# Dense feed-forward: gate/up weight halves regrouped by contraction rows, with loads, splits and matmuls changed to match

A Trainium2 kernel in raw Bass, reviewed for correctness before it was run.

## The reference

~~~python
import math
import jax, jax.numpy as jnp
from jax import lax
import numpy as np
D_MODEL = 1024
BATCH = 1
SEQ = 256
DEPTH = 2
N_HEADS = 8
HEAD_DIM = 64
V_HEAD_DIM = 2 * HEAD_DIM
ATTN_QK_W = N_HEADS * 2 * HEAD_DIM
ATTN_V_W = N_HEADS * V_HEAD_DIM
Q_BLOCK = 128
CONV_W = 1024
CONV_K = 3
NUM_BUCKETS = 32
MAX_DISTANCE = 128
FF_DENSE = 2816
N_EXPERTS = 8
TOP_K = 2
FF_EXPERT = 3584
RMS_EPS = 1e-6
IN_W = 2 * ATTN_QK_W + ATTN_V_W + 3 * CONV_W + 2 * D_MODEL
N_DENSE_LAYERS = (DEPTH + 1) // 2
N_MOE_LAYERS = DEPTH // 2
kernel_name = "hybrid_diffattn_shortconv_moe_trunk"
def lambda_init_fn(layer_idx):
    return 0.8 - 0.6 * math.exp(-0.3 * layer_idx)
def rmsnorm(x, g):
    xf = x.astype(jnp.float32)
    y = xf * lax.rsqrt(jnp.mean(xf * xf, axis=-1, keepdims=True) + RMS_EPS)
    return (y * g.astype(jnp.float32)).astype(x.dtype)
def t5_causal_bucket(dist):
    max_exact = NUM_BUCKETS // 2
    is_small = dist < max_exact
    d = jnp.maximum(dist, 1).astype(jnp.float32)
    large = max_exact + (jnp.log(d / max_exact) / math.log(MAX_DISTANCE / max_exact)
                         * (NUM_BUCKETS - max_exact)).astype(jnp.int32)
    large = jnp.minimum(large, NUM_BUCKETS - 1)
    return jnp.where(is_small, dist, large)
def diff_attention(q, k, v, bias_dist, lam, lam_init, subln_g):
    B, S = q.shape[0], q.shape[1]
    nblk = S // Q_BLOCK
    scale = HEAD_DIM ** -0.5
    qb = q.reshape(B, nblk, Q_BLOCK, N_HEADS, 2, HEAD_DIM).swapaxes(0, 1)
    kf = k.astype(jnp.float32)
    vf = v.astype(jnp.float32)
    kpos = jnp.arange(S, dtype=jnp.int32)
    g = subln_g.astype(jnp.float32) * (1.0 - lam_init)
    def one_block(args):
        blk, qblk = args
        qpos = blk * Q_BLOCK + jnp.arange(Q_BLOCK, dtype=jnp.int32)
        dist = qpos[:, None] - kpos[None, :]
        bias = bias_dist[:, jnp.maximum(dist, 0)]
        s = jnp.einsum('bqhmd,bkhmd->bhmqk', qblk.astype(jnp.float32) * scale, kf)
        s = s + bias[None, :, None]
        s = jnp.where(dist >= 0, s, -jnp.inf)
        p = jax.nn.softmax(s, axis=-1)
        w = p[:, :, 0] - lam * p[:, :, 1]
        o = jnp.einsum('bhqk,bkhe->bqhe', w, vf)
        o = o * lax.rsqrt(jnp.mean(o * o, axis=-1, keepdims=True) + RMS_EPS) * g
        return o
    out = lax.map(one_block, (jnp.arange(nblk, dtype=jnp.int32), qb))
    return out.swapaxes(0, 1).reshape(B, S, ATTN_V_W).astype(q.dtype)
def short_gated_conv(h, gate_b, gate_c, conv_w):
    u = gate_c * h
    up = jnp.pad(u, ((0, 0), (CONV_K - 1, 0), (0, 0)))
    S = h.shape[1]
    y = conv_w[0] * up[:, 0:S] + conv_w[1] * up[:, 1:S + 1] + conv_w[2] * up[:, 2:S + 2]
    return gate_b * y
def swiglu(h, w_gu, w_down):
    gu = h @ w_gu
    g, u = jnp.split(gu, 2, axis=-1)
    return (jax.nn.silu(g) * u) @ w_down
def moe_swiglu(h, router_w, w_gu, w_down):
    B, S, D = h.shape
    xf = h.reshape(B * S, D)
    logits = (xf @ router_w).astype(jnp.float32)
    top_v, top_i = lax.top_k(logits, TOP_K)
    gates = jax.nn.softmax(top_v, axis=-1)
    cw = jnp.sum(jax.nn.one_hot(top_i, N_EXPERTS, dtype=jnp.float32) * gates[..., None], axis=1)
    cw = cw.astype(h.dtype)
    out = jnp.zeros_like(xf)
    for e in range(N_EXPERTS):
        out = out + cw[:, e:e + 1] * swiglu(xf, w_gu[e], w_down[e])
    return out.reshape(B, S, D)
def setup_inputs(seed: int = 0) -> dict:
    key = jax.random.key(seed)
    ks = jax.random.split(key, 17)
    f32 = jnp.float32
    nrm = lambda k, shape, s: (jax.random.normal(k, shape, f32) * s)
    x = jax.random.normal(ks[0], (BATCH, SEQ, D_MODEL), f32)
    rel_bias = nrm(ks[1], (NUM_BUCKETS, N_HEADS), 0.5)
    mix_norm_g = 1.0 + nrm(ks[2], (DEPTH, D_MODEL), 0.02)
    w_in = nrm(ks[3], (DEPTH, D_MODEL, IN_W), D_MODEL ** -0.5)
    lam_qk = nrm(ks[4], (DEPTH, 4, HEAD_DIM), 0.1)
    subln_g = 1.0 + nrm(ks[5], (DEPTH, V_HEAD_DIM), 0.02)
    conv_w = nrm(ks[6], (DEPTH, CONV_K, CONV_W), CONV_K ** -0.5)
    w_o_attn = nrm(ks[7], (DEPTH, ATTN_V_W, D_MODEL), ATTN_V_W ** -0.5)
    w_o_conv = nrm(ks[8], (DEPTH, CONV_W, D_MODEL), CONV_W ** -0.5)
    w_o = nrm(ks[9], (DEPTH, D_MODEL, D_MODEL), D_MODEL ** -0.5)
    ffn_norm_g = 1.0 + nrm(ks[10], (DEPTH, D_MODEL), 0.02)
    dense_w_gate_up = nrm(ks[11], (N_DENSE_LAYERS, D_MODEL, 2 * FF_DENSE), D_MODEL ** -0.5)
    dense_w_down = nrm(ks[12], (N_DENSE_LAYERS, FF_DENSE, D_MODEL), FF_DENSE ** -0.5)
    router_w = nrm(ks[13], (N_MOE_LAYERS, D_MODEL, N_EXPERTS), D_MODEL ** -0.5)
    expert_w_gate_up = nrm(ks[14], (N_MOE_LAYERS, N_EXPERTS, D_MODEL, 2 * FF_EXPERT), D_MODEL ** -0.5)
    expert_w_down = nrm(ks[15], (N_MOE_LAYERS, N_EXPERTS, FF_EXPERT, D_MODEL), FF_EXPERT ** -0.5)
    final_norm_g = 1.0 + nrm(ks[16], (D_MODEL,), 0.02)
    return {"x": x, "rel_bias": rel_bias, "mix_norm_g": mix_norm_g, "w_in": w_in,
            "lam_qk": lam_qk, "subln_g": subln_g, "conv_w": conv_w,
            "w_o_attn": w_o_attn, "w_o_conv": w_o_conv, "w_o": w_o,
            "ffn_norm_g": ffn_norm_g, "dense_w_gate_up": dense_w_gate_up,
            "dense_w_down": dense_w_down, "router_w": router_w,
            "expert_w_gate_up": expert_w_gate_up, "expert_w_down": expert_w_down,
            "final_norm_g": final_norm_g}
def reference(x, rel_bias, mix_norm_g, w_in, lam_qk, subln_g, conv_w, w_o_attn, w_o_conv, w_o,
              ffn_norm_g, dense_w_gate_up, dense_w_down, router_w, expert_w_gate_up,
              expert_w_down, final_norm_g):
    B, S, D = x.shape
    dists = jnp.arange(S, dtype=jnp.int32)
    bias_dist = rel_bias.astype(jnp.float32)[t5_causal_bucket(dists)].T
    offs = np.cumsum([ATTN_QK_W, ATTN_QK_W, ATTN_V_W, CONV_W, CONV_W, CONV_W, D_MODEL]).tolist()
    for l in range(DEPTH):
        h = rmsnorm(x, mix_norm_g[l])
        z = h @ w_in[l]
        q, k, v, ch, cb, cc, ga, gc = jnp.split(z, offs, axis=-1)
        q = q.reshape(B, S, N_HEADS, 2, HEAD_DIM)
        k = k.reshape(B, S, N_HEADS, 2, HEAD_DIM)
        v = v.reshape(B, S, N_HEADS, V_HEAD_DIM)
        lq = lam_qk[l].astype(jnp.float32)
        lam_init = lambda_init_fn(l)
        lam = jnp.exp(jnp.sum(lq[0] * lq[1])) - jnp.exp(jnp.sum(lq[2] * lq[3])) + lam_init
        a = diff_attention(q, k, v, bias_dist, lam, lam_init, subln_g[l])
        c = short_gated_conv(ch, cb, cc, conv_w[l])
        merged = jax.nn.sigmoid(ga) * (a @ w_o_attn[l]) + jax.nn.sigmoid(gc) * (c @ w_o_conv[l])
        x = x + merged @ w_o[l]
        h = rmsnorm(x, ffn_norm_g[l])
        if l % 2 == 0:
            f = swiglu(h, dense_w_gate_up[l // 2], dense_w_down[l // 2])
        else:
            f = moe_swiglu(h, router_w[l // 2], expert_w_gate_up[l // 2], expert_w_down[l // 2])
        x = x + f
    return rmsnorm(x, final_norm_g)
_drawn_inputs = setup_inputs
def setup_inputs(seed=0):
    import zlib
    import numpy as np
    out = dict(_drawn_inputs(seed))
    spreads = {}
    factors = {}
    for name, (base, spread) in spreads.items():
        noise = np.random.default_rng([zlib.crc32(name.encode()), seed]).standard_normal(out[name].shape)
        drawn = base * np.exp(spread * noise) if base else spread * noise
        out[name] = __import__('jax').numpy.asarray(drawn.astype(out[name].dtype))
    for name, factor in factors.items():
        out[name] = (out[name] * factor).astype(out[name].dtype)
    return out
~~~

## The kernel before

This version passed the check below.

Parts that the change does not touch are left out, as marked.

~~~python
import math
from contextlib import ExitStack
import concourse.bass as bass
from concourse import mybir
P = 128
F32 = mybir.dt.float32
F32R = mybir.dt.float32r
I32 = mybir.dt.int32
ALU = mybir.AluOpType
ACT = mybir.ActivationFunctionType
AX = mybir.AxisListType.X
D = 1024
SEQ = 256
TT = SEQ // P
KC = D // P
HEADS = 8
HD = 64
NBUCKETS = 32
EPS = 1e-6
DEPTH = 2
FF = 2816
FE = 3584
EXPERTS = 8
CHUNK = 512
HALF = 2048
RAW = 6
SPLIT = 3
FFW = 256
FSTEPS = FF // FFW
MSTEPS = FE // CHUNK
SLOTS = 3
COLS = EXPERTS + SLOTS + 1
LINE = 384
BIG = 1e30
MIX_HALVES = 44
DENSE_HALVES = 3 * FSTEPS
BLOCK_HALVES = 6 * MSTEPS
CYCLES = BLOCK_HALVES // RAW
# ... lines 39 to 41 left out
UNIT = [("q", 0), ("k", 0), ("v", 0), ("q", 1), ("k", 1), ("v", 1), ("ch", 0), ("cc", 0), ("cb", 0),
        ("ch", 1), ("cc", 1), ("cb", 1), ("ga", 0), ("ga", 1), ("gc", 0), ("gc", 1),
        ("conv", 0), ("conv", 1), ("attn", 0), ("attn", 1), ("wo", 0), ("wo", 1)]
UNITS = len(UNIT)
W_IN_COL = {"q": 0, "k": D, "v": 2 * D, "ch": 3 * D, "cb": 4 * D, "cc": 5 * D, "ga": 6 * D, "gc": 7 * D}
S_CONV, S_ATTN, S_WO = (2 * UNIT.index((kind, 0)) for kind in ("conv", "attn", "wo"))
# ... lines 48 to 66 left out
JOBS = mixer_jobs()
JOB_BANKS = {"scores": (4, 5), "turn_w": (6,), "values": (7,), "turn_a": (6,),
             "turn_qk": (4, 5), "turn_u": (4, 5), "turn_b": (4, 5), "turn_m": (6, 7)}
TURNS_OF_ROWS = ("turn_qk", "turn_u", "turn_b")
# ... lines 71 to 80 left out
BANK_AT, JOB_BEFORE, BANK_USES, LAST_JOB = count_bank_uses()
ROW_UNITS = [("q", 0), ("k", 0), ("q", 1), ("k", 1), ("cb", 0), ("cb", 1)]
ACT_ROWS = {(layer, u): 2 * (6 * layer + i + 1) for layer in range(DEPTH) for i, u in enumerate(ROW_UNITS)}
NORM_AT = {0: 0, 1: MIX_HALVES, 2: MIX0[1], 3: MOE0}
NORM_BANK = {0: 0, 1: 4, 2: 0, 3: 4}
X_ADDS = {1: 4, 2: 8, 3: 12}
def lambda_init(layer):
    return 0.8 - 0.6 * math.exp(-0.3 * layer)
def build(nc, x, rel_bias, mix_norm_g, w_in, lam_qk, subln_g, conv_w, w_o_attn, w_o_conv, w_o,
          ffn_norm_g, dense_gu, dense_down, router_w, expert_gu, expert_down, final_norm_g,
          bucket_of, out):
    lines = nc.dram_tensor("bias_lines", (HEADS, P, LINE), F32, kind="Internal").ap()
    with ExitStack() as ctx:
        def sb(name, shape, dt=F32):
            return ctx.enter_context(nc.sbuf_tensor(name, shape, dt))
        def sem(name):
            return ctx.enter_context(nc.semaphore(name))
# ... lines 98 to 100 left out
        X = sb("X", [P, TT, D])
# ... lines 102 to 139 left out
        head_nwi = sb("head_nwi", [P, 2], I32)
        rtr = sb("rtr", [P, KC * EXPERTS])
        rtr_parts = sb("rtr_parts", [P, KC, 2, EXPERTS], F32R)
        logits = sb("logits", [P, TT, EXPERTS])
        beats = sb("beats", [P, TT, EXPERTS, EXPERTS])
        ties = sb("ties", [P, TT, EXPERTS, EXPERTS])
        earlier = sb("earlier", [P, EXPERTS, EXPERTS])
        rank = sb("rank", [P, TT, EXPERTS])
        chosen = sb("chosen", [P, 2, TT, EXPERTS])
# ... lines 149 to 168 left out
        bank = [ctx.enter_context(nc.psum_tensor(f"bank{b}", [P, CHUNK], F32)) for b in range(8)]
# ... lines 170 to 184 left out
        bucket = prob[0:NBUCKETS + 1, 0, :]
        lam_flat = k_buf[:, 0:DEPTH * 4 * HD]
        lamq = lam_flat.rearrange("p (l i d) -> p l i d", l=DEPTH, i=4)
        ffT_hi, ffT_lo = cT_hi[:, 0:CHUNK], cT_lo[:, 0:CHUNK]
        y_hi, y_lo = cT_hi[:, CHUNK:CHUNK + D], cT_lo[:, CHUNK:CHUNK + D]
        pick_r = cT_hi[:, 1536:1792].rearrange("p (t j) -> p t j", t=TT)
        spread_r = cT_hi[:, 1792:2048].rearrange("p (t j) -> p t j", t=TT)
        pick = prob[:, 0, 0:256].rearrange("p (t j) -> p t j", t=TT)
        xg_hi, xg_lo = hT_hi[:, 0:D], hT_lo[:, 0:D]
        hr_hi, hr_lo = tok_d(aT_hi), tok_d(aT_lo)
        x_in = [sem(f"x_in{t}") for t in range(TT)]
        relb_in, bucket_in, lam_in, sub_in, conv_in, rtr_in, gain_in = (
            sem(n) for n in ("relb_in", "bucket_in", "lam_in", "sub_in", "conv_in", "rtr_in", "gain_in"))
        line_out, bias_in, out_sent = sem("line_out"), sem("bias_in"), sem("out_sent")
        landed = [sem(f"landed{i}") for i in range(RAW)]
        early_in = {MOE0 + i: sem(f"early_in{i}") for i in range(RAW // 2, RAW)}
        hi_ready, lo_ready, half_used = sem("hi_ready"), sem("lo_ready"), sem("half_used")
        bank_full = {b: sem(f"bank_full{b}") for b in (4, 5, 6, 7)}
        const_ready = sem("const_ready")
        conv_ps, conv_sb = sem("conv_ps"), sem("conv_sb")
        sum_ps = sem("sum_ps")
        line_ps, line_sb, relb_ready = sem("line_ps"), sem("line_sb"), sem("relb_ready")
        gsub_ready, scaled = sem("gsub_ready"), sem("scaled")
        lam_sums, lam_exp = sem("lam_sums"), sem("lam_exp")
        dve_step = sem("dve_step")
        pool_step = sem("pool_step")
        x_new = sem("x_new")
        ss_ready, hrow_ready, norm_ps = sem("ss_ready"), sem("hrow_ready"), sem("norm_ps")
        hT_hi_ready, hT_lo_ready = sem("hT_hi_ready"), sem("hT_lo_ready")
        act_rows, dve_rows = sem("act_rows"), sem("dve_rows")
        qk_ready, v_ready, ch_ready = sem("qk_ready"), sem("v_ready"), sem("ch_ready")
# ... lines 216 to 228 left out
        route_ready, moe_init = sem("route_ready"), sem("moe_init")
        e_silu, e_rows, e_turn, e_hi, e_lo = sem("e_silu"), sem("e_rows"), sem("e_turn"), sem("e_hi"), sem("e_lo")
        y_hi_ready, y_lo_ready, scatter_ps, x_add = sem("y_hi_ready"), sem("y_lo_ready"), sem("scatter_ps"), sem("x_add")
        pick_r_ready, pick_ready = sem("pick_r_ready"), sem("pick_ready")
        spread_ps, spread_ready = sem("spread_ps"), sem("spread_ready")
        gather_ps, xg_act, xg_dve = sem("gather_ps"), sem("xg_act"), sem("xg_dve")
        col_ready, moe_step = sem("col_ready"), sem("moe_step")
        early_raw = {MOE0 + RAW // 2: v_buf[:, :],
                     MOE0 + RAW // 2 + 1: bias[:, :, :].rearrange("p h j -> p (h j)")[:, 0:HALF],
                     MOE0 + RAW // 2 + 2: k_buf[:, :]}
        def load_half(sp, n, src, cyc=0, slot_free=False):
            if n >= RAW and not slot_free:
                sp.wait_ge(lo_ready, n - RAW + 1 + RAW * cyc)
            dst = w_raw[:, n % RAW, :]
            sp.dma_start(dst.rearrange("p (a b) -> p a b", a=src.shape[1]), src).then_inc(landed[n % RAW], 16)
        def load_early(sp, n, src):
            sp.wait_ge(lo_ready, n - RAW + 1)
            sp.sem_inc(landed[n % RAW], 16)
            dst = early_raw[n]
            sp.dma_start(dst.rearrange("p (a b) -> p a b", a=src.shape[1]), src).then_inc(early_in[n], 16)
        def split_hi(act, n, cyc=0, early=False):
            act.wait_ge(landed[n % RAW], 16 * (n // RAW + 1) + 16 * cyc)
            if early:
                act.wait_ge(early_in[n], 16)
            if n >= SPLIT:
                act.wait_ge(half_used, n - SPLIT + 1 + RAW * cyc)
            act.activation(w_hi[:, n % SPLIT, :], early_raw[n] if early else w_raw[:, n % RAW, :],
                           ACT.Copy).then_inc(hi_ready, 1)
        def split_lo(eng, n, cyc=0, early=False):
            eng.wait_ge(hi_ready, n + 1 + RAW * cyc)
            eng.tensor_tensor(w_lo[:, n % SPLIT, :], early_raw[n] if early else w_raw[:, n % RAW, :], w_hi[:, n % SPLIT, :],
                              ALU.subtract).then_inc(lo_ready, 1)
        def product(pe, dst, hi, lo, whi, wlo, first, last):
            pe.matmul(dst, hi, whi, start=first, stop=False, skip_group_check=True)
            pe.matmul(dst, hi, wlo, start=False, stop=False, skip_group_check=True)
            return pe.matmul(dst, lo, whi, start=False, stop=last, skip_group_check=True)
        def half_parts(n, rows_, c):
            a = w_hi[:, n % SPLIT, :].rearrange("p (k c) -> p k c", k=rows_)[:, c]
            b = w_lo[:, n % SPLIT, :].rearrange("p (k c) -> p k c", k=rows_)[:, c]
            return a, b
        def unit_out(eng, layer, u):
            kind, i = UNIT[u]
            if kind in ("q", "k", "cb"):
                eng.wait_ge(act_rows, ACT_ROWS[layer, (kind, i)])
# ... lines 273 to 298 left out
        def rows_turned(eng, layer, s):
            past = [j for t in range(s) for j in JOBS[t] if j[0] in TURNS_OF_ROWS]
            if past:
                job_in_bank(eng, layer, past[-1], 5)
        def cols_of(w, c0, hf):
            return w.rearrange("(k p) n -> p k n", p=P)[:, 4 * hf:4 * hf + 4, c0:c0 + CHUNK]
        def mixer_source(layer, s):
            u, hf = unit_of(s)
# ... lines 307 to 309 left out
            return cols_of({"conv": w_o_conv, "attn": w_o_attn, "wo": w_o}[kind][layer], CHUNK * i, hf)
        gu_view = dense_gu[0].rearrange("(k p) (two n) -> p k two n", p=P, two=2)
        down_view = dense_down[0].rearrange("(j p) n -> p j n", p=P)
        def bank_quads(b):
# ... lines 314 to 316 left out
        def _(sp):
            for t in range(TT):
                sp.dma_start(X[:, t, :], x[0, P * t:P * t + P, :]).then_inc(x_in[t], 16)
            sp.dma_start(gain, mix_norm_g[0].partition_broadcast(P)).then_inc(gain_in, 16)
            load_half(sp, 0, mixer_source(0, 0))
            load_half(sp, 1, mixer_source(0, 1))
            sp.dma_start(relb[0:NBUCKETS, :], rel_bias).then_inc(relb_in, 16)
            sp.dma_start(bucket, bucket_of).then_inc(bucket_in, 16)
            sp.dma_start(conv_rows[:, :], conv_w.rearrange("l w (c p) -> (l w c) p", p=P)).then_inc(conv_in, 16)
            load_half(sp, 2, mixer_source(0, 2))
            sp.dma_start(lam_flat, lam_qk.rearrange("l i d -> (l i d)").partition_broadcast(P)).then_inc(lam_in, 16)
            sp.dma_start(gsub[:, :, :].rearrange("p l e -> p (l e)"),
                         subln_g.rearrange("l e -> (l e)").partition_broadcast(P)).then_inc(sub_in, 16)
            for s in range(3, RAW + 2):
                load_half(sp, s, mixer_source(0, s))
            sp.wait_ge(line_out, 16 * 2)
            for c0, j0, n in ((0, SEQ - 1, P), (P, SEQ - 1 - P, 2 * P)):
                sp.dma_start(bias[:, :, c0:c0 + n],
                             bass.AP(tensor=lines.tensor, offset=j0,
                                     ap=[[LINE - 1, P], [P * LINE, HEADS], [1, n]])).then_inc(bias_in, 16)
            for s in range(RAW + 2, MIX_HALVES):
                load_half(sp, s, mixer_source(0, s))
            n = DENSE0
            for hf in range(2):
                load_half(sp, n + hf, gu_view[:, :, hf, 0:FFW])
            with sp.Fori(0, (FSTEPS - 1) // 2) as it:
                for i in range(2):
                    m = 2 * it + 1 + i
                    for hf in range(2):
                        load_half(sp, n + 2 + 3 * i + hf, gu_view[:, :, hf, bass.ds(FFW * m, FFW)], it)
                    load_half(sp, n + 4 + 3 * i, down_view[:, bass.ds(2 * (m - 1), 2), :], it)
            load_half(sp, n + DENSE_HALVES - 1, down_view[:, 2 * (FSTEPS - 1):2 * FSTEPS, :])
            for s in range(MIX_HALVES):
                load_half(sp, MIX0[1] + s, mixer_source(1, s))
            def stream_expert(e, b, opening=False):
                gu = expert_gu[0, e].rearrange("(k p) (two n) -> p k two n", p=P, two=2)
                down = expert_down[0, e].rearrange("(j p) n -> p j n", p=P)
                def gate_up(i, m):
                    return gu[:, 4 * (i % 2):4 * (i % 2) + 4, i // 2, bass.ds(CHUNK * m, CHUNK)]
                def down_rows(i, m):
                    return down[:, bass.ds(4 * m + 2 * i, 2), :]
                def load_step(m, cyc):
                    for i in range(4):
                        load_half(sp, MOE0 + 4 + i, gate_up(i, m), cyc)
                    for i in range(2):
                        load_half(sp, MOE0 + 8 + i, down_rows(i, m - 1), cyc)
                for i in range(3):
                    load_half(sp, MOE0 + i, gate_up(i, 0), CYCLES * b)
                if opening:
                    job_in_bank(sp, 1, ("values", HEADS - 1), 7)
# ... lines 367 to 371 left out
                    for i in range(2, 4):
                        load_half(sp, MOE0 + 4 + i, gate_up(i, 1))
                    load_half(sp, MOE0 + 8, down_rows(0, 0))
                    load_half(sp, MOE0 + 9, down_rows(1, 0), slot_free=True)
                    for i in range(2):
                        load_half(sp, MOE0 + 10 + i, gate_up(i, 2), slot_free=True)
                    for i in range(2, 4):
                        load_half(sp, MOE0 + 10 + i, gate_up(i, 2))
                    for i in range(2):
                        load_half(sp, MOE0 + 14 + i, down_rows(i, 1))
                    with sp.Fori(3, MSTEPS) as m:
                        load_step(m, m - 1)
                else:
                    load_half(sp, MOE0 + 3, gate_up(3, 0), CYCLES * b)
                    with sp.Fori(1, MSTEPS) as m:
                        load_step(m, CYCLES * b + m - 1)
                for i in range(2):
                    load_half(sp, MOE0 + BLOCK_HALVES - 2 + i, down_rows(i, MSTEPS - 1), CYCLES * b)
            stream_expert(0, 0, opening=True)
            with sp.Fori(1, EXPERTS) as b:
# ... lines 392 to 394 left out
            with sp.If(last >= EXPERTS):
                with sp.Fori(EXPERTS, last + 1) as b:
                    e = sp.value_load(ctl_i[0:1, bass.ds(b - (EXPERTS - 1), 1)], min_val=0, max_val=EXPERTS - 1)
                    stream_expert(e, b)
            for t in range(TT):
# ... lines 400 to 403 left out
        def _(pool):
# ... lines 405 to 412 left out
            pool.iota(iota_1[:, :], pattern=[[1, P]], base=1, channel_multiplier=0,
                      allow_small_or_imprecise_dtypes=True).then_inc(const_ready, 1)
            pool.affine_select(out=earlier[:, :, :], in_=ones[:, 0:EXPERTS * EXPERTS].rearrange("p (e j) -> p e j", e=EXPERTS),
                               compare_op=ALU.is_gt, fill=0.0, base=0,
                               pattern=[[1, EXPERTS], [-1, EXPERTS]], channel_multiplier=0).then_inc(const_ready, 1)
# ... lines 418 to 422 left out
            def norm_split(q):
                pool.wait_ge(lo_ready, NORM_AT[q] + 1)
                split_lo(pool, NORM_AT[q] + 1)
            norm_split(0)
# ... lines 427 to 491 left out
        def _(act):
            def bias_lines():
                for h in range(HEADS):
                    act.wait_ge(line_ps, h + 1)
                    act.activation(bias[:, h, :], bank[4 + h % 4][:, 0:LINE], ACT.Copy).then_inc(line_sb, 1)
                    if h == 0:
                        act.wait_ge(conv_ps, 1)
                        act.activation(convT[:, :, :, :].rearrange("p l w c -> p (l w c)"),
                                       bank[4][:, LINE:LINE + DEPTH * 3 * KC], ACT.Copy).then_inc(conv_sb, 1)
                    if h % 4 == 3:
                        act.wait_ge(line_sb, h + 1)
# ... lines 503 to 515 left out
                act.activation(part[:, :], X[:, t, :], ACT.Square,
                               accum_out=ssq[:, t:t + 1]).then_inc(ss_ready, 1)
            def norm_hi(q, t):
                for g in range(2):
                    act.wait_ge(norm_ps, 4 * q + 2 * t + g + 1)
                    act.activation(k_tok(hT_hi)[:, 4 * g:4 * g + 4, P * t:P * t + P],
                                   bank_quads(NORM_BANK[q] + 2 * t + g), ACT.Copy).then_inc(hT_hi_ready, 1)
            def norm(q):
                norm_sums(q, 0)
                if q == 0:
                    norm_sums(q, 1)
                    split_hi(act, 0)
                    norm_hi(q, 0)
                    split_hi(act, 1)
                else:
                    split_hi(act, NORM_AT[q] + 1)
                    norm_hi(q, 0)
                    norm_sums(q, 1)
                norm_hi(q, 1)
            def next_gain(q, source):
                act.wait_ge(hrow_ready, 2 * q)
                act.wait_ge(cT_lo_ready, q + 1)
                act.dma_start(gain, source.partition_broadcast(P)).then_inc(gain_in, 16)
            def mixer(layer):
                n0 = MIX0[layer]
                for s in range(MIX_HALVES + 1):
                    if s < MIX_HALVES - 1:
                        split_hi(act, n0 + s + 2)
                    if s == 38 and layer == 1:
                        act.wait_ge(rtr_in, 16)
                        act.activation(rtr_parts[:, :, 0, :], rtr[:, :].rearrange("p (k e) -> p k e", e=EXPERTS),
                                       ACT.Copy).then_inc(rtr_hi_ready, 1)
                    if s == 2 and layer == 0:
                        bias_lines()
                    if s == 30 and layer == 0:
                        next_gain(1, ffn_norm_g[0])
                    if s == 30 and layer == 1:
                        next_gain(3, ffn_norm_g[1])
                        act.dma_start(rtr[:, :].rearrange("p (k e) -> p k e", e=EXPERTS),
                                      router_w[0].rearrange("(k p) e -> p k e", p=P)).then_inc(rtr_in, 16)
                    for kind, i in JOBS[s - 1] if s else []:
                        if kind == "scores":
                            act.wait_ge(biased, HEADS * layer + i + 1)
                            for t, c0, c1 in ((0, 0, P), (1, P, LINE)):
                                for m in range(2):
                                    act.activation(prob[:, m, c0:c1], prob[:, m, c0:c1], ACT.Exp,
                                                   bias=nmax[:, 2 * t + m:2 * t + m + 1],
                                                   accum_out=psum_row[:, 2 * t + m:2 * t + m + 1]).then_inc(exp_ready, 1)
                    for u in range(UNITS):
# ... lines 565 to 570 left out
                        if kind != "cc":
                            act.wait_ge(half_used, n0 + s)
                        if kind in ("q", "k", "cb"):
                            rows_turned(act, layer, s)
# ... lines 575 to 638 left out
                            act.activation(k_tok(cT_hi)[:, 4 * i:4 * i + 4, :], yTv, ACT.Copy).then_inc(cT_hi_ready, 1)
                        if kind == "turn_m":
                            for t in range(TT):
                                full(6 + t)
                                act.activation(k_tok(hT_hi)[:, 4 * i:4 * i + 4, P * t:P * t + P], bank_quads(6 + t),
                                               ACT.Copy).then_inc(mT_hi_ready, 1)
            def dense():
                def silu(m):
                    for t in range(TT):
                        act.wait_ge(d_rows, 2 * m + 1)
                        act.activation(tok_c(part)[:, t, 0:FFW], bank[t][:, 0:FFW], ACT.Silu).then_inc(d_silu, 1)
                def turn_hi(m):
                    act.wait_ge(d_turn, m + 1)
                    act.activation(ffT_hi, bank[2][:, :], ACT.Copy).then_inc(d_hi, 1)
                n0 = DENSE0
                split_hi(act, n0 + 2)
                act.wait_ge(half_used, n0 + 2)
                silu(0)
                split_hi(act, n0 + 3)
                with act.Fori(0, (FSTEPS - 1) // 2) as it:
                    for i in range(2):
                        m = 2 * it + 1 + i
                        n = n0 + 2 + 3 * i
                        split_hi(act, n + 2, it)
                        turn_hi(m - 1)
                        split_hi(act, n + 3, it)
                        split_hi(act, n + 4, it)
                        act.wait_ge(half_used, n + 2 + RAW * it)
                        silu(m)
                turn_hi(FSTEPS - 1)
            def experts():
                act.wait_ge(hrow_ready, 8)
                for t in range(TT):
                    act.activation(hr_hi[:, t, :], hrow[:, t, :], ACT.Copy).then_inc(hr_hi_ready, 1)
                split_hi(act, MOE0 + 2)
                act.wait_ge(gap_ready, 1)
                act.activation(gap[:, :], gap[:, :], ACT.Exp).then_inc(gap_exp, 1)
                act.wait_ge(seats_ready, 1)
                act.activation(places[:, :, :].rearrange("p a e -> p (a e)"), bank[5][:, 0:3 * EXPERTS],
                               ACT.Copy).then_inc(places_out, 1)
                def gathered(g):
                    for i, b, dst in ((0, 6, xg_hi[:, 0:CHUNK]), (2, 3, xg_lo[:, 0:CHUNK])):
                        act.wait_ge(gather_ps, 4 * g + i + 1)
                        act.activation(dst, bank[b][:, :], ACT.Copy).then_inc(xg_act, 1)
                def take_y(b):
                    act.wait_ge(half_used, MOE0 + BLOCK_HALVES * b)
# ... lines 685 to 694 left out
                def block(b, opening=False, closing=False):
                    c = CYCLES * b
                    if not opening:
                        split_hi(act, MOE0, c)
                        split_hi(act, MOE0 + 1, c)
                        take_y(b)
                        split_hi(act, MOE0 + 2, c)
                    for i in range(3, 6):
                        split_hi(act, MOE0 + i, c, early=opening)
                    act.wait_ge(half_used, MOE0 + 4 + BLOCK_HALVES * b)
                    silu(b, 0)
# ... lines 706 to 709 left out
                    with act.Fori(1, MSTEPS) as m:
                        cm = c + m - 1
                        split_hi(act, MOE0 + 6, cm)
                        turn_hi(b, m - 1)
                        for i in range(7, 11):
                            split_hi(act, MOE0 + i, cm)
                        act.wait_ge(half_used, MOE0 + 8 + RAW * cm)
                        silu(b, m)
                        split_hi(act, MOE0 + 11, cm)
                    turn_hi(b, MSTEPS - 1)
                    if not closing:
# ... lines 721 to 750 left out
        def _(dve):
# ... lines 752 to 772 left out
            def add_sums(q, t):
                if t == 0:
                    dve.wait_ge(sum_ps, q)
                else:
                    dve.wait_ge(half_used, NORM_AT[q])
                for hf in range(2):
                    b = 4 + 2 * t + hf if q == 2 else 2 * hf + t
# ... lines 780 to 788 left out
            def norm(q):
# ... lines 790 to 799 left out
                norm_lo(q, 1)
                dve.wait_ge(lo_ready, NORM_AT[q] + 2)
            def mixer(layer):
                n0 = MIX0[layer]
                for s in range(MIX_HALVES + 1):
# ... lines 805 to 826 left out
                    for u in range(UNITS):
# ... lines 828 to 834 left out
                        if kind in ("cc", "conv", "attn"):
                            dve.wait_ge(half_used, n0 + s)
                        if kind == "cc":
                            dve.wait_ge(ch_ready, 4 * layer + 2 * i + 2)
# ... lines 839 to 985 left out
            def experts():
# ... lines 987 to 991 left out
                def make_pick(g, rest_only=False):
                    dve.tensor_copy(seat[:, :], seats[:, :, bass.ds(g, 1)].rearrange("p c o -> p (c o)")).then_inc(col_ready, 1)
                    dve.wait_ge(col_ready, g + 1)
                    for t in range(TT):
# ... lines 996 to 1000 left out
                def gathered(g):
                    for i, b, dst in ((1, 7, xg_hi[:, CHUNK:D]), (3, 6, xg_lo[:, CHUNK:D])):
                        dve.wait_ge(gather_ps, 4 * g + i + 1)
                        dve.tensor_copy(dst, bank[b][:, :]).then_inc(xg_dve, 1)
                def take_y(b):
                    for hf in range(2):
# ... lines 1007 to 1097 left out
        def _(pe):
            def bias_lines():
# ... lines 1100 to 1104 left out
                for h in range(HEADS):
# ... lines 1106 to 1109 left out
                    pe.matmul(bank[4 + h % 4][:, 0:LINE], relb_bc[0:NBUCKETS + 1, h, :], bucket,
                              start=True, stop=True).then_inc(line_ps, 1)
            def norm_turn(q, t):
                pe.wait_ge(hrow_ready, 2 * q + t + 1)
                for g in range(2):
# ... lines 1115 to 1118 left out
            def mixer(layer):
                n0 = MIX0[layer]
                def half(s, tiles, chunks=range(4)):
                    u, hf = unit_of(s)
                    hi, lo = {"conv": (k_tok(cT_hi), k_tok(cT_lo)),
                              "attn": (k_tok(aT_hi), k_tok(aT_lo))}.get(UNIT[u][0], (k_tok(hT_hi), k_tok(hT_lo)))
                    pe.wait_ge(lo_ready, n0 + s + 1)
                    for t in tiles:
                        for c in chunks:
# ... lines 1128 to 1133 left out
                for s in range(MIX_HALVES):
# ... lines 1135 to 1145 left out
                    if s in (1, MIX_HALVES - 1):
                        for t in range(TT):
# ... lines 1148 to 1150 left out
                            if s == 1 and t == 0:
                                half(s, (t,), (0, 1))
                                norm_turn(2 * layer, 1)
                                ins = half(s, (t,), (2, 3))
                            else:
# ... lines 1156 to 1205 left out
                            pe.wait_ge(wgtT_ready, head + 1)
                            pe.wait_ge(v_ready, 4 * layer + (2 if i < 4 else 4))
                            e = slice(P * i, P * i + P)
                            pe.matmul(bank[7][:, 0:P], wgtT[:, 0:P], v_rows[:, 0, e], start=True, stop=True)
                            pe.matmul(bank[7][:, P:2 * P], wgtT[:, P:2 * P], v_rows[:, 0, e], start=True, stop=False)
                            pe.matmul(bank[7][:, P:2 * P], wgtT[:, 2 * P:LINE], v_rows[:, 1, e], start=False,
                                      stop=True).then_inc(bank_full[7], 1)
                        if kind == "turn_a":
                            pe.wait_ge(arow_ready, 2 * head + 2)
                            for t in range(TT):
                                ins = pe.transpose(bank[6][:, P * t:P * t + P], arow[:, t, :], ident[:, :])
                            ins.then_inc(bank_full[6], 1)
            def dense():
                n0 = DENSE0
                hi, lo = k_tok(hT_hi), k_tok(hT_lo)
                def tile_half(n, hf, t, chunks=range(KC)):
                    for k in chunks:
                        whi, wlo = half_parts(n + hf, KC, k)
                        ins = product(pe, bank[t][:, FFW * hf:FFW * (hf + 1)], hi[:, k, P * t:P * t + P],
                                      lo[:, k, P * t:P * t + P], whi, wlo, k == 0, k == KC - 1)
                    return ins
                def first_gate_up(n):
                    norm_turn(1, 0)
                    for t in range(TT):
                        pe.wait_ge(hT_lo_ready, 4 + 2 * (t + 1))
                        pe.wait_ge(lo_ready, n + 1)
                        tile_half(n, 0, t)
                        pe.wait_ge(lo_ready, n + 2)
                        if t == 0:
                            tile_half(n, 1, t, range(0, KC // 2))
                            norm_turn(1, 1)
                            tile_half(n, 1, t, range(KC // 2, KC))
                        else:
                            ins = tile_half(n, 1, t)
                    ins.then_inc(half_used, 2)
                def gate_up(n, cyc):
                    for hf in range(2):
                        pe.wait_ge(lo_ready, n + hf + 1 + RAW * cyc)
                        for t in range(TT):
                            ins = tile_half(n, hf, t)
                        ins.then_inc(half_used, 1)
                def turn(m):
                    pe.wait_ge(d_rows, 2 * m + 3)
                    for t in range(TT):
                        for j in range(2):
                            ins = pe.transpose(bank[2][:, SEQ * j + P * t:SEQ * j + P * t + P],
                                               tok_c(rows)[:, t, P * j:P * j + P], ident[:, :])
                    ins.then_inc(d_turn, 1)
                def down(n, cyc, m, closing=False):
                    pe.wait_ge(lo_ready, n + 1 + RAW * cyc)
                    pe.wait_ge(d_lo, m + 2)
                    for t in range(TT):
                        for j in range(2):
                            whi, wlo = half_parts(n, 2, j)
                            at = slice(SEQ * j + P * t, SEQ * j + P * t + P)
                            for hf in range(2):
                                cols = slice(CHUNK * hf, CHUNK * (hf + 1))
                                ins = product(pe, bank[4 + 2 * t + hf][:, :], ffT_hi[:, at], ffT_lo[:, at],
                                              whi[:, cols], wlo[:, cols], False, False)
                        if closing and t == 0:
                            ins.then_inc(sum_ps, 1)
                    ins.then_inc(half_used, 1)
                first_gate_up(n0)
                for b in range(4, 8):
                    pe.matmul(bank[b][:, :], zero_r[:, 0:P], zero_r[:, :], start=True, stop=False, skip_group_check=True)
                turn(0)
                with pe.Fori(0, (FSTEPS - 1) // 2) as it:
                    for i in range(2):
                        m = 2 * it + 1 + i
                        gate_up(n0 + 2 + 3 * i, it)
                        down(n0 + 4 + 3 * i, it, m - 1)
                        turn(m)
                down(n0 + DENSE_HALVES - 1, 0, FSTEPS - 1, closing=True)
            def experts():
                pe.wait_ge(rtr_lo_ready, 1)
                hi, lo = k_tok(hT_hi), k_tok(hT_lo)
                for t in range(TT):
                    norm_turn(3, t)
                    pe.wait_ge(hT_lo_ready, 12 + 2 * (t + 1))
                    for k in range(KC):
                        at = slice(P * t, P * t + P)
                        pe.matmul(bank[t][:, 0:2 * EXPERTS], hi[:, k, at],
                                  rtr_parts[:, k, :, :].rearrange("p a e -> p (a e)"),
                                  start=k == 0, stop=False, skip_group_check=True)
                        ins = pe.matmul(bank[t][:, 0:EXPERTS], lo[:, k, at], rtr_parts[:, k, 0, :],
                                        start=False, stop=k == KC - 1, skip_group_check=True)
                    ins.then_inc(logits_ps, 1)
                pe.wait_ge(mask_ready, 1)
                pe.wait_ge(const_ready, 4)
                for dst, terms in ((slice(0, 8), ((before, 0),)), (slice(8, 16), ((ones, 0), (before, 1))),
                                   (slice(16, 24), ((ones, 0), (ones, 1)))):
                    for i, (left, t) in enumerate(terms):
                        ins = pe.matmul(bank[5][:, dst], left[:, :], mask[:, t, :], start=i == 0, stop=i == len(terms) - 1)
                ins.then_inc(place_ps, 1)
                def gather(g):
                    pe.wait_ge(pick_r_ready, 2 * g + 2)
                    for i, (src, k0, b) in enumerate(((hr_hi, 0, 6), (hr_hi, 4, 7), (hr_lo, 0, 3), (hr_lo, 4, 6))):
# ... lines 1303 to 1309 left out
                        ins.then_inc(gather_ps, 1)
                def up(n, cyc, b):
                    for hf in range(2):
                        pe.wait_ge(lo_ready, n + hf + 1 + RAW * cyc)
                        for c in range(4):
                            k = 4 * hf + c
# ... lines 1316 to 1319 left out
                def turn(b, m):
# ... lines 1321 to 1323 left out
                    ins.then_inc(e_turn, 1)
                def down(n, cyc, b, m):
                    pe.wait_ge(e_lo, MSTEPS * b + m + 2)
                    for i in range(2):
                        pe.wait_ge(lo_ready, n + i + 1 + RAW * cyc)
                        for j in range(2):
                            whi, wlo = half_parts(n + i, 2, j)
# ... lines 1331 to 1417 left out
_INS = ["x", "rel_bias", "mix_norm_g", "w_in", "lam_qk", "subln_g", "conv_w", "w_o_attn", "w_o_conv", "w_o",
        "ffn_norm_g", "dense_w_gate_up", "dense_w_down", "router_w", "expert_w_gate_up", "expert_w_down",
        "final_norm_g"]
def kernel(**inputs):
# ... lines 1422 to 1426 left out
    for name in _INS:
        arrays[f"in_{name}"] = np.ascontiguousarray(inputs[name])
        args.append(nc.dram_tensor(f"in_{name}", arrays[f"in_{name}"].shape, F32, kind="ExternalInput").ap())
    arrays["bucket_of"] = bucket_lines()
    args.append(nc.dram_tensor("bucket_of", arrays["bucket_of"].shape, F32, kind="ExternalInput").ap())
    out = nc.dram_tensor("out", (1, SEQ, D), F32, kind="ExternalOutput").ap()
# ... lines 1433 to 1435 left out
~~~

## The change

Each streamed half of the dense gate/up weights used to hold either the gate or the up columns for all eight contraction chunks. It now holds four contraction chunks with gate and up columns side by side, so every matmul writes a full 512-column bank instead of 256 columns and the stationary operand is loaded half as often. Each half arrives as two DMAs: the gate part counts on the existing `landed` semaphore and the up part on a new `up_in` semaphore per raw slot. The ScalarE split waits for both, and two plain increments cover the two trailing halves that the rolled loop also waits on.

~~~diff
--- before.py
+++ after.py
@@ -196,8 +196,9 @@
         relb_in, bucket_in, lam_in, sub_in, conv_in, rtr_in, gain_in = (
             sem(n) for n in ("relb_in", "bucket_in", "lam_in", "sub_in", "conv_in", "rtr_in", "gain_in"))
         line_out, bias_in, out_sent = sem("line_out"), sem("bias_in"), sem("out_sent")
         landed = [sem(f"landed{i}") for i in range(RAW)]
+        up_in = [sem(f"up_in{i}") for i in range(RAW)]
         early_in = {MOE0 + i: sem(f"early_in{i}") for i in range(RAW // 2, RAW)}
         hi_ready, lo_ready, half_used = sem("hi_ready"), sem("lo_ready"), sem("half_used")
         bank_full = {b: sem(f"bank_full{b}") for b in (4, 5, 6, 7)}
         const_ready = sem("const_ready")
@@ -240,8 +241,14 @@
             if n >= RAW and not slot_free:
                 sp.wait_ge(lo_ready, n - RAW + 1 + RAW * cyc)
             dst = w_raw[:, n % RAW, :]
             sp.dma_start(dst.rearrange("p (a b) -> p a b", a=src.shape[1]), src).then_inc(landed[n % RAW], 16)
+        def load_gate_up(sp, n, hf, c0, cyc=0):
+            sp.wait_ge(lo_ready, n + hf - RAW + 1 + RAW * cyc)
+            slot = (n + hf) % RAW
+            dst = w_raw[:, slot, :].rearrange("p (k two c) -> p k two c", k=4, two=2)
+            for two, done in ((0, landed[slot]), (1, up_in[slot])):
+                sp.dma_start(dst[:, :, two, :], gu_view[:, 4 * hf:4 * hf + 4, two, bass.ds(c0, FFW)]).then_inc(done, 16)
         def load_early(sp, n, src):
             sp.wait_ge(lo_ready, n - RAW + 1)
             sp.sem_inc(landed[n % RAW], 16)
             dst = early_raw[n]
@@ -253,8 +260,12 @@
             if n >= SPLIT:
                 act.wait_ge(half_used, n - SPLIT + 1 + RAW * cyc)
             act.activation(w_hi[:, n % SPLIT, :], early_raw[n] if early else w_raw[:, n % RAW, :],
                            ACT.Copy).then_inc(hi_ready, 1)
+        def split_gate_up(act, n, cyc=0):
+            earlier = 1 if n >= DENSE0 + RAW else 0
+            act.wait_ge(up_in[n % RAW], 16 * (earlier + 1) + 16 * cyc)
+            split_hi(act, n, cyc)
         def split_lo(eng, n, cyc=0, early=False):
             eng.wait_ge(hi_ready, n + 1 + RAW * cyc)
             eng.tensor_tensor(w_lo[:, n % SPLIT, :], early_raw[n] if early else w_raw[:, n % RAW, :], w_hi[:, n % SPLIT, :],
                               ALU.subtract).then_inc(lo_ready, 1)
@@ -337,18 +348,21 @@
             for s in range(RAW + 2, MIX_HALVES):
                 load_half(sp, s, mixer_source(0, s))
             n = DENSE0
             for hf in range(2):
-                load_half(sp, n + hf, gu_view[:, :, hf, 0:FFW])
+                load_gate_up(sp, n, hf, 0)
             with sp.Fori(0, (FSTEPS - 1) // 2) as it:
                 for i in range(2):
                     m = 2 * it + 1 + i
                     for hf in range(2):
-                        load_half(sp, n + 2 + 3 * i + hf, gu_view[:, :, hf, bass.ds(FFW * m, FFW)], it)
+                        load_gate_up(sp, n + 2 + 3 * i, hf, FFW * m, it)
                     load_half(sp, n + 4 + 3 * i, down_view[:, bass.ds(2 * (m - 1), 2), :], it)
             load_half(sp, n + DENSE_HALVES - 1, down_view[:, 2 * (FSTEPS - 1):2 * FSTEPS, :])
+            sp.sem_inc(up_in[(n + DENSE_HALVES - 1) % RAW], 16)
             for s in range(MIX_HALVES):
                 load_half(sp, MIX0[1] + s, mixer_source(1, s))
+                if s == 0:
+                    sp.sem_inc(up_in[(n + DENSE_HALVES) % RAW], 16)
             def stream_expert(e, b, opening=False):
                 gu = expert_gu[0, e].rearrange("(k p) (two n) -> p k two n", p=P, two=2)
                 down = expert_down[0, e].rearrange("(j p) n -> p j n", p=P)
                 def gate_up(i, m):
@@ -527,9 +541,9 @@
                     split_hi(act, 0)
                     norm_hi(q, 0)
                     split_hi(act, 1)
                 else:
-                    split_hi(act, NORM_AT[q] + 1)
+                    (split_gate_up if q == 1 else split_hi)(act, NORM_AT[q] + 1)
                     norm_hi(q, 0)
                     norm_sums(q, 1)
                 norm_hi(q, 1)
             def next_gain(q, source):
@@ -539,9 +553,9 @@
             def mixer(layer):
                 n0 = MIX0[layer]
                 for s in range(MIX_HALVES + 1):
                     if s < MIX_HALVES - 1:
-                        split_hi(act, n0 + s + 2)
+                        (split_gate_up if n0 + s + 2 == DENSE0 else split_hi)(act, n0 + s + 2)
                     if s == 38 and layer == 1:
                         act.wait_ge(rtr_in, 16)
                         act.activation(rtr_parts[:, :, 0, :], rtr[:, :].rearrange("p (k e) -> p k e", e=EXPERTS),
                                        ACT.Copy).then_inc(rtr_hi_ready, 1)
@@ -650,20 +664,20 @@
                 def turn_hi(m):
                     act.wait_ge(d_turn, m + 1)
                     act.activation(ffT_hi, bank[2][:, :], ACT.Copy).then_inc(d_hi, 1)
                 n0 = DENSE0
-                split_hi(act, n0 + 2)
+                split_gate_up(act, n0 + 2)
                 act.wait_ge(half_used, n0 + 2)
                 silu(0)
-                split_hi(act, n0 + 3)
+                split_gate_up(act, n0 + 3)
                 with act.Fori(0, (FSTEPS - 1) // 2) as it:
                     for i in range(2):
                         m = 2 * it + 1 + i
                         n = n0 + 2 + 3 * i
                         split_hi(act, n + 2, it)
                         turn_hi(m - 1)
-                        split_hi(act, n + 3, it)
-                        split_hi(act, n + 4, it)
+                        split_gate_up(act, n + 3, it)
+                        split_gate_up(act, n + 4, it)
                         act.wait_ge(half_used, n + 2 + RAW * it)
                         silu(m)
                 turn_hi(FSTEPS - 1)
             def experts():
@@ -1217,27 +1231,25 @@
                             ins.then_inc(bank_full[6], 1)
             def dense():
                 n0 = DENSE0
                 hi, lo = k_tok(hT_hi), k_tok(hT_lo)
-                def tile_half(n, hf, t, chunks=range(KC)):
-                    for k in chunks:
-                        whi, wlo = half_parts(n + hf, KC, k)
-                        ins = product(pe, bank[t][:, FFW * hf:FFW * (hf + 1)], hi[:, k, P * t:P * t + P],
+                def tile_half(n, hf, t):
+                    for c in range(4):
+                        k = 4 * hf + c
+                        whi, wlo = half_parts(n + hf, 4, c)
+                        ins = product(pe, bank[t][:, :], hi[:, k, P * t:P * t + P],
                                       lo[:, k, P * t:P * t + P], whi, wlo, k == 0, k == KC - 1)
                     return ins
                 def first_gate_up(n):
                     norm_turn(1, 0)
                     for t in range(TT):
                         pe.wait_ge(hT_lo_ready, 4 + 2 * (t + 1))
                         pe.wait_ge(lo_ready, n + 1)
                         tile_half(n, 0, t)
+                        if t == 0:
+                            norm_turn(1, 1)
                         pe.wait_ge(lo_ready, n + 2)
-                        if t == 0:
-                            tile_half(n, 1, t, range(0, KC // 2))
-                            norm_turn(1, 1)
-                            tile_half(n, 1, t, range(KC // 2, KC))
-                        else:
-                            ins = tile_half(n, 1, t)
+                        ins = tile_half(n, 1, t)
                     ins.then_inc(half_used, 2)
                 def gate_up(n, cyc):
                     for hf in range(2):
                         pe.wait_ge(lo_ready, n + hf + 1 + RAW * cyc)
~~~

## The check

The check is the build for the chip, then a run in the instruction-level simulator with its race detector on. The run must end, and the outputs must be finite and agree with the reference within bounds. The ways it can end:

A. it passes
B. a data race: two accesses to the same memory (SBUF, PSUM or DRAM) that nothing orders, a PSUM bank conflict among them
C. a semaphore race: a wait that different increments can meet, or an increment or clear that is not ordered with a wait and can change what the wait sees
D. deadlock or hang: instructions wait on each other for ever, whether the build finds the cycle, the simulator stops, or the run times out
E. NaN or inf turns up in an output or on the way
F. wrong values: finite, but they differ from the reference by more than the check allows
G. a read of memory that was never written or still holds another tile's data, or an access out of bounds
H. the build refuses the kernel: no space, an operand or instruction that the hardware rules do not allow, or a check of the builder such as low-precision accumulation
I. the chip stops the program with an error

## The review, before the run

The constants are taken as DENSE0 = 44, DENSE_HALVES = 33, MIX0[1] = 77, RAW = 6 and SPLIT = 3. The line defining the offsets is not shown, but `NORM_AT`, `MIX_HALVES` and the loops fit these values.

**`up_in` counts (least trusted place).** Gate/up halves are 44, 45, then 46, 47, 49, 50 plus 6·it for it = 0..4.
- Slot 2 holds 44, then 50+6·it. The waits are 16, then 32+16·it, because `n >= DENSE0 + RAW` makes `earlier` 1 at 50. They match.
- Slot 3 holds only 45. `norm(1)` waits for 16.
- Slot 1 holds 49+6·it. The wait is 16+16·it.
- Slots 4 and 5 hold 46+6·it and 47+6·it. First waits are 16. In the loop, n = 52 and 53 wait for 32+16·it, which is 96 at it = 4.
- Five DMAs give slots 4 and 5 only 80 each, since 76 is the closing down half and 77 the next mixer's first half. The added `sem_inc` calls hit 76 % 6 = 4 and 77 % 6 = 5, so both reach 96.

**Order of those increments.** `sp.sem_inc(up_in[...], 16)` for slot 4 follows `load_half(76)`, which waits for lo_ready 71, so half 70's up DMA was already observed by ScalarE. For slot 5 it follows `load_half(77)`, which waits for lo_ready 72. Neither wait depends on the ScalarE splits of 76 and 77, so there is no cycle. No wait can be met by a mixture of increments. `load_early` already uses `sem_inc` on a DMA semaphore.

**Coverage of splits.** Half 44 comes from the mixer at s = 42, 45 from `norm(1)`, 46 and 47 from the head of `dense`, and the rest from `n + 3` and `n + 4`. Down halves stay on `split_hi`, except the closing one, 76. `split_lo` follows `hi_ready`, so it inherits both DMA waits.

**`landed`.** It still receives one 16 per half, so `16 * (n // RAW + 1) + 16 * cyc` holds. Half 77 needs 208, which is 13 loads of slot 5.

**Raw slot reuse.** `load_gate_up` waits for `n + hf - RAW + 1 + RAW * cyc` before either DMA. The two DMAs write interleaved but disjoint columns. The two unordered `bias[:, :, c0:c0+n]` loads in the passing version have the same interleaved form.

**Layout.** The slot is `(k two c)` with 4·2·256 = 2048. `half_parts(n + hf, 4, c)` gives 512 columns, gate then up, which matches `bank[t][:, 0:FFW]` for silu and the old up columns. Source and destination are both [128, 4, 256]. The column offset ends at 256·10+256 = 2816.

**PSUM.** `start` is true only for k == 0, in half 0, and half 1 continues the same bank. Banks 0 and 1 alternate independently, and nothing else starts a group in them meanwhile. The output is 512 fp32, one bank. By the Trainium skill's PSUM page, a start clears the bank's bits only on the quadrants written, so open groups in different banks are safe. `silu` waits for both halves through half_used. `turn(m)` waits for `2 * m + 3` before the next `gate_up`, which covers DVE's reads as before.

**`first_gate_up`.** `norm_turn(1, 1)` now precedes the lo_ready 46 wait. Its hrow needs ScalarE and DVE work that follows `norm_turn(1, 0)`, not the second half's matmuls. It writes banks 6 and 7 while bank 0 is open. Tile 1 still waits for hT_lo_ready 8, so zeroing banks 4 to 7 stays protected. Bank 1 is first written after hrow_ready 4, which follows the residual reads. `half_used` still rises by 2.

**Split slots.** `half_used` increments and the SPLIT waits are unchanged: ScalarE splits 49 after 47, and gate_up's first half supplies 47.

**Numerics.** Each output adds the same products in the same k order, so values should be unchanged.

**Build.** There are six more semaphores and ten dynamic DMAs in the SP loop instead of six. The expert loops already have comparable dynamic addressing. `earlier` is a local name and does not disturb the tensor. `gu_view` is bound before the SP block runs.

Chances: A 91%, B 2%, C 2%, D 2%, E 0.5%, F 1%, G 0.5%, H 1%, I 0%.

Forecast: A

## The result

The version passed the check. It also gave the right result on a Trainium2 chip.

## An earlier try

An earlier version of this change failed with a semaphore race:

~~~text
SemaphoreRace: SP (I-238) increments semaphore 122:up_in4 from 80 to 96 and is not ordered after Activation (I-1922)'s wait for it >= 80, which can be met by SP (I-174) (incremented it to 80) and also by this update: on hardware the wait may pass after either.
~~~

From that version to this one:

~~~diff
--- before.py
+++ after.py
@@ -350,23 +350,24 @@
             n = DENSE0
             for hf in range(2):
                 load_gate_up(sp, n, hf, 0)
             with sp.Fori(0, (FSTEPS - 1) // 2) as it:
                 for i in range(2):
                     m = 2 * it + 1 + i
                     for hf in range(2):
                         load_gate_up(sp, n + 2 + 3 * i, hf, FFW * m, it)
                     load_half(sp, n + 4 + 3 * i, down_view[:, bass.ds(2 * (m - 1), 2), :], it)
-            for s in (DENSE_HALVES - 1, DENSE_HALVES):
-                sp.sem_inc(up_in[(n + s) % RAW], 16)
             load_half(sp, n + DENSE_HALVES - 1, down_view[:, 2 * (FSTEPS - 1):2 * FSTEPS, :])
+            sp.sem_inc(up_in[(n + DENSE_HALVES - 1) % RAW], 16)
             for s in range(MIX_HALVES):
                 load_half(sp, MIX0[1] + s, mixer_source(1, s))
+                if s == 0:
+                    sp.sem_inc(up_in[(n + DENSE_HALVES) % RAW], 16)
             def stream_expert(e, b, opening=False):
                 gu = expert_gu[0, e].rearrange("(k p) (two n) -> p k two n", p=P, two=2)
                 down = expert_down[0, e].rearrange("(j p) n -> p j n", p=P)
                 def gate_up(i, m):
                     return gu[:, 4 * (i % 2):4 * (i % 2) + 4, i // 2, bass.ds(CHUNK * m, CHUNK)]
                 def down_rows(i, m):
                     return down[:, bass.ds(4 * m + 2 * i, 2), :]
                 def load_step(m, cyc):
                     for i in range(4):
~~~

## Which parts matter

Each of these was run through the same check:

- the change without its part at lines 341 to 351 (from `load_half(sp, n + hf, gu_view[:, :, hf, 0:FFW])`) of the kernel before: deadlocked ("DeadlockException: Deadlock detected! / simulate(): machine quiescent with 33 timeline(s) still parked — deadlock: /   core 0 I-1049: parked on SemWait { wait: SyncWait { sync_type: semaphore, id: 128, ant_name: Some("lo_ready"), wait_mode: sem_ge_imm, wait_value: Some(45), wait_reg: None }, receive_overhead_ns: 8 }")

## Why

The constants fit the printed code, though the line that sets `DENSE0` is left out: the dense section starts at half 44 and has 33 halves, and its loop runs five trips with `it` = 0 to 4.

**The counts of `up_in`.** Slot 4 takes the up parts of halves 46, 52, 58, 64 and 70, which makes 80. Slot 5 takes 47, 53, 59, 65 and 71, also 80.

On the last trip `split_gate_up(act, n + 3, it)` and `split_gate_up(act, n + 4, it)` with n = 49 stand for halves 76 and 77. They wait for 32 + 64 = 96. No up DMA exists for those halves, since 76 is the closing down half and 77 belongs to the next mixer. The two `sp.sem_inc` calls supply the missing 16 each. Without them ScalarE would stay at 80 against 96 (not run).

The data of 76 and 77 is not guarded by `up_in` at all. It is guarded by `landed`, which `split_hi` still waits for: 16·9 + 64 = 208 for half 76, the thirteenth load of slot 4.

**Where the extra increments stand.** The earlier try settles this. It made both increments straight after the loop. There SP's last wait was for half 75, `lo_ready` 70, which covers halves 0 to 69. Half 70's split waits for `up_in` 80 (n = 52, `it` = 3), and its up DMA might still have been in flight at 64. A plain increment could then have made 80 before half 70's up columns had landed. The tool reported the missing order: `up_in4 from 80 to 96`, not ordered after a wait for 80.

In the present version the slot 4 increment follows `load_half` of 76, which waits for `lo_ready` 71. Half 70 has then been split, so ScalarE's wait for 80 is past. The slot 5 increment follows `load_half` of 77, which waits for 72 and so covers half 71. Moving that one up beside the slot 4 increment would leave half 71 uncovered (not run).

Neither SP wait needs halves 76 or 77 to be split, so the later place creates no cycle.

**Every wait has a producer.** The run without the SP part, which drops the new loads and both plain increments, bears on this. Loads through the old `load_half` never touch `up_in`. In ScalarE's mixer the wait in `split_gate_up` for half 44 comes before the `split_hi` that raises `hi_ready` to 45. `split_lo` of half 44 waits for that and only then raises `lo_ready` to 45. So `lo_ready` stops at 44, and the printed waiter is parked on 45. The message does not name its engine, and several waits in the code have that value.

**Two DMAs into one slot.** Both are issued after `sp.wait_ge(lo_ready, n + hf - RAW + 1 + RAW * cyc)`, so the slot's former half has been split. They write disjoint columns, `dst[:, :, two, :]`. ScalarE waits for both semaphores before it reads, and `split_lo` inherits this through `hi_ready`. Later up DMAs on one slot are ordered by the same `lo_ready` wait, so no wait can be met by a later one.

**One accumulation group over two halves.** `k = 4 * hf + c` with `k == 0` starts the group once, in half 0. Had the test been `c == 0`, half 1 would have started afresh and lost chunks 0 to 3 (not run). `half_parts(n + hf, 4, c)` gives gate then up, 512 columns, the same places `silu` and the product read before.

**The bank's reuse.** Half 0 now overwrites the up columns too. `pe.wait_ge(d_rows, 2 * m + 3)` in `turn(m)` precedes the next `gate_up`. The DVE lines that raise `d_rows` are not printed; the passing run supports them, but the text alone does not prove them.

The evidence does not show any gain in speed. No run dropped the matmul part or the ScalarE part alone.

## On a chip

The version did give the right result on a Trainium2 chip, but one such run shows one set of DMA timings. The Trainium skill, in "DMA: Bandwidth & Descriptors", says the engines that a DMA runs on, up to 16, finish independently and only the full 16 means the data has landed, so an early plain increment like the earlier try's could have let a split read stale columns there. No chip run of that try is shown.

## The review in hindsight

The forecast was right. The deciding step was the paragraph on the order of the two plain increments: slot 4's "follows `load_half(76)`, which waits for lo_ready 71, so half 70's up DMA was already observed by ScalarE", and slot 5's follows 77 and `lo_ready` 72. The earlier try failed for want of exactly that order, on `up_in4` between 80 and 96.

The count of 80 against 96 for slots 4 and 5, with halves 76 and 77 named as the phantom gate/up halves, was also right. The check that neither SP wait needs those splits rightly ruled out that cycle.

Its statement that bank 1 is first written after the residual reads rests partly on lines that are not printed; nothing in the runs contradicts it.

## What to carry to other kernels

When a rolled loop waits on a semaphore for items that have no DMA of their own in the last trip, count the shortfall. If a plain increment supplies it, check that another wait guards any data those items read. Then look at the waits the incrementing engine has passed, and check that no earlier wait on that semaphore can be met by the plain increment before the DMA that it counts has landed; here they prove that every such wait is already past. A matching total is not enough: the earlier try had the right total and failed as a semaphore race. When a new wait is added on one engine, check that every load path that feeds it raises the semaphore, because the run with the old loads deadlocked.
